# A change to a kernel

A Trainium2 kernel in Tile. Each change is traced through the code before it is run; then its result is given, and at the end why.

## The inputs

From the reference program:

~~~python
D_MODEL = 1024
BATCH = 1
SEQ = 1024
DEPTH = 1
DEC_BATCH = 8
DEC_SEQ = 8
PAST_LEN = 4096
PAGE_SIZE = 128
GDN_DK = 128
GDN_DV = 128
GDN_HEADS = D_MODEL // GDN_DV
GDN_KEY_DIM = GDN_HEADS * GDN_DK
GDN_VAL_DIM = GDN_HEADS * GDN_DV
CONV_WIDTH = 4
CONV_DIM = 2 * GDN_KEY_DIM + GDN_VAL_DIM
GDN_CHUNK = 64
SWA_HD = 64
SWA_HEADS = D_MODEL // SWA_HD
SWA_KV_HEADS = SWA_HEADS // 4
SWA_GROUP = SWA_HEADS // SWA_KV_HEADS
SWA_Q_DIM = SWA_HEADS * SWA_HD
SWA_KV_DIM = SWA_KV_HEADS * SWA_HD
WINDOW = 128
D_FF = 4 * D_MODEL
PLE_DIM = 256
EPS = 1e-6
IN_DIM = CONV_DIM + GDN_VAL_DIM + 2 * GDN_HEADS + SWA_Q_DIM + 2 * SWA_KV_DIM + 2 * D_MODEL
kernel_name = 'hybrid_gdn_swa_decoder_step'
_drawn_inputs = setup_inputs
def setup_inputs(seed: int = 0) -> dict:
    key = jax.random.key(seed)
    ks = jax.random.split(key, 32)
    f32 = jnp.float32
    nrm = lambda k, shape, s: jax.random.normal(k, shape, f32) * s
    dt = jnp.exp(jax.random.uniform(ks[10], (DEPTH, GDN_HEADS), f32, np.log(1e-3), np.log(1e-1)))
    return {
        'x_prompt': nrm(ks[0], (BATCH, SEQ, D_MODEL), 1.0),
        'x_sample': nrm(ks[1], (DEC_BATCH, DEC_SEQ, D_MODEL), 1.0),
        'cache_conv': nrm(ks[2], (DEPTH, DEC_BATCH, CONV_WIDTH - 1, CONV_DIM), 1.0),
        'state_gdn': nrm(ks[3], (DEPTH, DEC_BATCH, GDN_HEADS, GDN_DK, GDN_DV), 0.1),
        'cache_swa_k': nrm(ks[4], (DEPTH, DEC_BATCH, WINDOW, SWA_KV_HEADS, SWA_HD), 1.0),
        'cache_swa_v': nrm(ks[5], (DEPTH, DEC_BATCH, WINDOW, SWA_KV_HEADS, SWA_HD), 1.0),
        'p_prompt': nrm(ks[6], (DEPTH, BATCH, SEQ, PLE_DIM), 1.0),
        'p_sample': nrm(ks[7], (DEPTH, DEC_BATCH, DEC_SEQ, PLE_DIM), 1.0),
        'norm_mix': 1.0 + nrm(ks[8], (DEPTH, D_MODEL), 0.1),
        'w_in': nrm(ks[9], (DEPTH, D_MODEL, IN_DIM), D_MODEL ** -0.5),
        'conv_w': nrm(ks[11], (DEPTH, CONV_WIDTH, CONV_DIM), 0.5),
        'a_log': jnp.log(jax.random.uniform(ks[12], (DEPTH, GDN_HEADS), f32, 1.0, 16.0)),
        'dt_bias': dt + jnp.log(-jnp.expm1(-dt)),
        'gdn_norm': 1.0 + nrm(ks[13], (DEPTH, GDN_DV), 0.1),
        'q_norm': 1.0 + nrm(ks[14], (DEPTH, SWA_HD), 0.1),
        'k_norm': 1.0 + nrm(ks[15], (DEPTH, SWA_HD), 0.1),
        'attn_sinks': nrm(ks[16], (DEPTH, SWA_HEADS), 0.5),
        'w_out': nrm(ks[17], (DEPTH, D_MODEL, D_MODEL), D_MODEL ** -0.5),
        'norm_ffn': 1.0 + nrm(ks[18], (DEPTH, D_MODEL), 0.1),
        'w_up': nrm(ks[19], (DEPTH, D_MODEL, D_FF), D_MODEL ** -0.5),
        'w_down': nrm(ks[20], (DEPTH, D_FF, D_MODEL), D_FF ** -0.5),
        'norm_ple': 1.0 + nrm(ks[21], (DEPTH, D_MODEL), 0.1),
        'w_ple_gate': nrm(ks[22], (DEPTH, D_MODEL, D_MODEL), D_MODEL ** -0.5),
        'w_ple_proj': nrm(ks[23], (DEPTH, PLE_DIM, D_MODEL), PLE_DIM ** -0.5),
    }
def setup_inputs(seed=0):
    import zlib
    import numpy as np
    out = dict(_drawn_inputs(seed))
    spreads = {}
    factors = {'q_norm': 4.546, 'attn_sinks': 12.356, 'norm_ple': 4.475}
    for name, (base, spread) in spreads.items():
        noise = np.random.default_rng([zlib.crc32(name.encode()), seed]).standard_normal(out[name].shape)
        drawn = base * np.exp(spread * noise) if base else spread * noise
        out[name] = __import__('jax').numpy.asarray(drawn.astype(out[name].dtype))
    for name, factor in factors.items():
        out[name] = (out[name] * factor).astype(out[name].dtype)
    return out
~~~

## The kernel

This version passes the check below. Parts that the changes do not touch are left out, as marked.

~~~python
from contextlib import ExitStack
import numpy as np
import concourse.bass as bass
import concourse.tile as tile
from concourse import mybir
from concourse._compat import with_exitstack
F32 = mybir.dt.float32
F32R = mybir.dt.float32r
AF = mybir.ActivationFunctionType
ALU = mybir.AluOpType
AX = mybir.AxisListType
PSUM = bass.MemoryType.PSUM
DRAM = bass.MemoryType.DRAM
P = 128
NP = 1024
NS = 64
T = NP + NS
NB = 8
KT = 8
H = 8
CH = ((0, 384), (384, 384), (768, 320))
RAWW = 3 + NP + NB * 11
CONVW = RAWW - 3
EPS = 1e-6
NEG = -1e30
NUP = 32
MS = 72
# ... lines 28 to 32 left out
def hybrid_layer(ctx: ExitStack, tc: tile.TileContext, d):
    nc = tc.nc
    act = nc.scalar.activation
    tt = nc.vector.tensor_tensor
    ts = nc.vector.tensor_scalar
    stt = nc.vector.scalar_tensor_tensor
    mm = nc.tensor.matmul
    dma = nc.sync.dma_start
    cp = ctx.enter_context(tc.tile_pool(name="cp", bufs=1))
    wp = ctx.enter_context(tc.tile_pool(name="wp", bufs=2))
    xp = ctx.enter_context(tc.tile_pool(name="xp", bufs=8))
    sm = ctx.enter_context(tc.tile_pool(name="sm", bufs=2))
    dr = ctx.enter_context(tc.tile_pool(name="dr", bufs=1, space=DRAM))
    pg = ctx.enter_context(tc.tile_pool(name="pg", bufs=3, space=PSUM))
# ... lines 47 to 49 left out
    def pool(stack, name, bufs=1, **kw):
        return stack.enter_context(tc.tile_pool(name=name, bufs=bufs, reuse_waits="tile", **kw))
# ... lines 52 to 58 left out
    def const(name, shape):
        t = cp.tile(shape, F32, name=name, tag=name)
        late.append((t, d[name]))
        return t
    cst = const("cst", [P, 5, P])
    ident, tri, half, ones, maskq = (cst[:, i] for i in range(5))
# ... lines 65 to 71 stand in the diff
    self32 = const("sel32", [P, 4])
    vec = cp.tile([P, 32], F32, name="vec")
    late.append((vec, d["vec"].broadcast_to([P, 32])))
    alog, dtb, sinks = vec[:, 0:8], vec[:, 8:16], vec[:, 16:32]
    pwr = cp.tile([P, 64], F32, name="pwr")
    nc.vector.memset(pwr, -0.5)
    sel = cp.tile([P, 4], F32R, name="sel")
    gn05, qn8 = cp.tile([P, 1], F32, name="gn05"), cp.tile([P, 1], F32, name="qn8")
    nsink = cp.tile([P, 16], F32, name="nsink")
    def load_constants():
        for t, src in late:
            dma(t, src)
        act(sel, self32, AF.Copy)
        ts(out=gn05, in0=par[:, 24:25], scalar1=0.5, scalar2=None, op0=ALU.mult)
# ... lines 86 to 92 stand in the diff
        if b == NUP // 4 - 1:
            ple_order = len(order)
            order += [(d["wpp"][u], 1024) for u in range(2)]
        order += [(d["wdn"][b, u], 1024) for u in range(4)]
    order += [(d["wpg"][f], 1024) for f in range(KT)]
    wst = dict(raw=[], split=[], used=0, narrow=None)
    def w_load():
        if len(wst["raw"]) < len(order):
            src, n = order[len(wst["raw"])]
            raw = wp.tile([P, 1024], F32, name="wr", tag="wr", bufs=3)
            dma(raw[:, :n], src)
            wst["raw"].append((raw, n))
    def w_split():
        i = len(wst["split"])
        if i < len(order):
            raw, n = wst["raw"][i]
            if n == 128:
                hi, lo = wst["narrow"], None
                rv = raw[:, :n].rearrange("p (k m) -> p k m", m=16)
                both = hi.rearrange("p (k m) -> p k m", m=32)
                hv, lv = both[:, :, 0:16], both[:, :, 16:32]
            else:
                if 0 <= i - ple_order < 2:
                    hi, lo = (xp.tile([P, T], F32R, name=z, tag=t)[:, :1024] for z, t in (("wph", "xh"), ("wpl", "xl")))
                else:
                    hi = wp.tile([P, 1024], F32R, name="wh", tag="wh")
# ... lines 119 to 125 stand in the diff
        wst["used"] += 1
        while len(wst["raw"]) < min(i + 3, len(order)):
            w_load()
        while len(wst["split"]) < min(i + 2, len(order)):
            w_split()
        return wst["split"][i]
    def gemm(wcol, M, rhs, evac, inter=False):
        for _ in gemm_steps(wcol, M, rhs, evac, inter):
            pass
    side = []
    def flush():
        while side:
            side.pop(0)()
    def gemm_steps(wcol, M, rhs, evac, inter=False):
        n = len(rhs)
        def part(ps, k, c0, w):
            a, b = wcol(k)
            h, l = rhs[k]
            mm(ps[:M, :w], a, h[:, c0 : c0 + w], start=(k == 0), stop=False)
            mm(ps[:M, :w], a, l[:, c0 : c0 + w], start=False, stop=False)
            mm(ps[:M, :w], b, h[:, c0 : c0 + w], start=False, stop=(k == n - 1))
            if side:
                side.pop(0)()
        def bank():
            return pg.tile([P, 512], F32, name="ps", tag="ps")
# ... lines 151 to 158 left out
        for c0, w in CH:
# ... lines 160 to 164 left out
    def tile_steps(rhs, evac, M=P, inter=False):
        hi, lo = next_w()
        yield from gemm_steps(lambda k: (hi[:, k * M : k * M + M], lo[:, k * M : k * M + M]), M, rhs, evac, inter)
    def gemm_tile(rhs, evac, M=P, inter=False):
        for _ in tile_steps(rhs, evac, M, inter):
            pass
    def split_scaled(src, hi, lo, scale):
        act(hi, src, AF.Copy, scale=scale)
        stt(out=lo, in0=src, scalar=scale, in1=hi.bitcast(F32), op0=ALU.mult, op1=ALU.subtract)
    def col_rsqrt(sqs, selcols, M, mul, add, rb, np_):
        rows = rb[:M]
# ... lines 176 to 181 left out
        for c0, w in CH:
            sq = sqs(c0, w)
            hi = np_.tile([P, 384], F32R, name="nhi", tag="nhi", bufs=2)[:, :w]
            lo = np_.tile([P, 384], F32R, name="nlo", tag="nlo", bufs=2)[:, :w]
            act(hi, sq, AF.Copy)
            nc.gpsimd.tensor_tensor(lo, sq, hi.bitcast(F32), ALU.subtract)
            yield
            if prev:
                total(*prev)
            prev = (c0, w, hi, lo)
        yield
        total(*prev)
        n = 64 * M
        comp = sm.tile([P, 17], F32, name="comp", tag="comp")
        dma(comp[:n], rows)
        nc.gpsimd.tensor_scalar(out=comp[:n], in0=comp[:n], scalar1=mul, scalar2=add, op0=ALU.mult, op1=ALU.add)
        nc.gpsimd.tensor_tensor(comp[:n], comp[:n], pwr[:n, :17], ALU.pow)
        dd = dr.tile([M, T], F32, name="rsd", tag=f"rsd{M}", bufs=3)
        dma(dd.rearrange("m (p s) -> (m p) s", s=17), comp[:n])
# ... lines 201 to 210 stand in the diff
            mm(ps[:m, c : c + 1], acc[:, c * P : c * P + m], ones[:, 0:1], start=True, stop=True)
        for m, cs in ((P, slice(0, full)), (w - full * P, slice(full, n))):
            if m:
                ts(out=comp[:m, cs], in0=ps[:m, cs], scalar1=mul, scalar2=add, op0=ALU.mult, op1=ALU.add)
                nc.gpsimd.tensor_tensor(comp[:m, cs], comp[:m, cs], pwr[:m, cs], ALU.pow)
        ps = pst()
        for c in range(n):
            m = min(P, w - c * P)
# ... lines 219 to 226 stand in the diff
            rsqrt_pe(acc[:, c0 : c0 + w], c0, w, mul, add, rb, np_)
    def squares(src, np_):
        def f(c0, w):
            t = np_.tile([P, 384], F32, name="nsq", tag="nsq", bufs=2)[:, :w]
            act(t, src[:, c0 : c0 + w], AF.Square)
            return t
        return f
    xs = [(xp.tile([P, T], F32R, name="xh", tag="xh"), xp.tile([P, T], F32R, name="xl", tag="xl")) for _ in range(KT)]
    ectx = ctx.enter_context(ExitStack())
# ... lines 236 to 256 stand in the diff
        yield from tile_steps(xs, conv_raw(f, raw))
        return conv_rest(f, raw, cvp, dst)
    def conv_rest(f, raw, cvp, dst):
        rs = raw[:, 3 + NP :].rearrange("p (b t) -> p b t", t=11)
        nc.gpsimd.tensor_copy(cstate[:, f, 0:3], raw[:, NP : NP + 3])
        nc.gpsimd.tensor_copy(cstate[:, f, 3:27].rearrange("p (b t) -> p b t", t=3), rs[:, :, 8:11])
        c = cvp.tile([P, RAWW], F32, name="cacc", tag="cacc", bufs=2)
        cc = c[:, :CONVW]
        act(cc, raw[:, 0:CONVW], AF.Copy, scale=cw[:, f, 0:1])
        for j in range(1, 4):
            stt(out=cc, in0=raw[:, j : j + CONVW], scalar=cw[:, f, j : j + 1], in1=cc, op0=ALU.mult, op1=ALU.add)
        th = raw
        act(th[:, :CONVW], cc, AF.Tanh, scale=0.5)
        v = lambda z: z[:, NP + 3 : RAWW].rearrange("p (b t) -> p b t", t=11)[:, :, 0:8]
        if callable(dst):
            dst = dst()
        if dst is None:
            sg = cvp.tile([P, NS], F32, name="sg", tag="sg", bufs=2)
            stt(out=sg.rearrange("p (b t) -> p b t", t=8), in0=v(th), scalar=1.0, in1=v(c), op0=ALU.add, op1=ALU.mult)
            stt(out=c[:, :NP], in0=th[:, :NP], scalar=1.0, in1=c[:, :NP], op0=ALU.add, op1=ALU.mult)
            return c, sg
# ... lines 278 to 346 stand in the diff
        small(n, 64) for n in ("gc", "ngc", "egl", "ekd", "emid", "gex", "nre", "wsc", "egls"))
    gcs, ngcs, ekds, gexs, nres = (small(n, 8, NS) for n in ("gcs", "ngcs", "ekds", "gexs", "nres"))
    beta, betas = small("beta", 64), small("betas", 8, NS)
    xts = small("xts", H * NS + MS - NS)
# ... lines 351 to 353 left out
    qs = mp.tile([64, NB, 4, 4, 8], F32, name="qs")
# ... lines 355 to 357 left out
    rq, rqs = mp.tile([P, 8, 2, 8], F32, name="rq"), mp.tile([P, NB], F32, name="rqs")
    kctx = ctx.enter_context(ExitStack())
    sv = pool(kctx, "sv")
    k1 = kctx.enter_context(ExitStack())
    kp = pool(k1, "kp", 2)
    def tmp(name, n, parts=P):
# ... lines 364 to 380 stand in the diff
        e, s, s2, q = (lg4[:ntok, i, :n] for i in range(4))
        stt(out=e, in0=a, scalar=-1.0, in1=a, op0=ALU.mult, op1=ALU.min)
        act(e, e, AF.Exp)
        ts(out=s, in0=e, scalar1=2.0, scalar2=None, op0=ALU.add)
        nc.vector.reciprocal(s, s)
        tt(s, s, e, ALU.mult)
        tt(s2, s, s, ALU.mult)
        ts(out=q, in0=s2, scalar1=1.0 / 17, scalar2=None, op0=ALU.mult)
        for k in (15, 13, 11, 9, 7, 5, 3):
            stt(out=q, in0=q, scalar=1.0 / k, in1=s2, op0=ALU.add, op1=ALU.mult)
        stt(out=q, in0=q, scalar=1.0, in1=s, op0=ALU.add, op1=ALU.mult)
        ts(out=a, in0=a, scalar1=0.0, scalar2=None, op0=ALU.max)
        stt(out=a, in0=q, scalar=2.0, in1=a, op0=ALU.mult, op1=ALU.add)
        g = tmp("g" + sfx, n, ntok)
        stt(out=v3(g), in0=v3(a), scalar=-1.0, in1=bc(ea), op0=ALU.mult, op1=ALU.mult)
        return g
# ... lines 397 to 406 stand in the diff
    mm(pc[:, 128:192], half, g, start=True, stop=True)
    act(gc, pc[:, 0:64], AF.Copy)
    ts(out=ngc, in0=gc, scalar1=-1.0, scalar2=None, op0=ALU.mult)
    act(egl, pc[:, 64:128], AF.Exp)
    tt(ekd, pc[:, 64:128], gc, ALU.subtract)
    act(ekd, ekd, AF.Exp)
    act(gex, gc, AF.Exp)
    tt(emid[0:64], pc[0:64, 128:192], gc[0:64], ALU.subtract)
    stt(out=emid[64:128], in0=pc[64:128, 128:192], scalar=-1.0, in1=gc[64:128], op0=ALU.mult, op1=ALU.add)
# ... lines 416 to 418 left out
    tt(gbs.rearrange("p (h b) -> p h b", b=NB), gs[:, :, None].broadcast_to([NS, H, NB]),
       bsel[:, None, :].broadcast_to([NS, H, NB]), ALU.mult)
    mm(pc[:NS, 0:8], tris, gs, start=True, stop=True)
    mm(pc[:NS, 8:16], blks, gs, start=True, stop=True)
# ... lines 423 to 431 left out
    pt = pst()
# ... lines 433 to 455 left out
    def tok_major(src, samp, dst, scale, then=None):
# ... lines 457 to 464 left out
        pt = pst()
# ... lines 466 to 476 left out
    def key_rows(h, kT):
        dma(kTd[h], kT[:, :T])
        E = kp.tile([P, T], F32, name="E", tag="E")
# ... lines 480 to 502 left out
    def key_products(h, kT, E):
        kk = kp.tile([P, 8, P], F32, name="kk", tag="kk", bufs=1)
        for hf in range(2):
            ps = psc()
            for c in range(4):
                o = (hf * 4 + c) * P
                mm(ps[:, c * P : c * P + P], kT[:, o : o + P], kT[:, o : o + P], start=True, stop=True)
            tt(kk[:, hf * 4 : hf * 4 + 4].rearrange("p c f -> p (c f)"), ps, E[:, hf * 512 : hf * 512 + 512], ALU.mult)
            act(kk[64:128, hf * 4 : hf * 4 + 4, 0:64], ps[64:128].rearrange("p (c f) -> p c f", f=P)[:, :, 0:64], AF.Copy)
        for hf in range(2):
            r = slice(hf * 64, hf * 64 + 64)
            dma(kkL[hf, h].rearrange("c j i -> j c i"), kk[r, :, r])
        dma(kkB[h], kk[64:128, :, 0:64])
        if h % 4 == 3:
            for hf in range(2):
                o = hf * 64 + (h - 3) * 8
                dma(LT[o : o + 32], kkL[hf, h - 3 : h + 1].rearrange("h c j i -> (h c) j i"))
        ps = pst()
        mm(ps[:MS, :NS], kT[:, NP : NP + MS], kT[:, NP:T], start=True, stop=True)
        act(kks[:, h * NS : h * NS + NS], ps[:NS, :NS], AF.Copy)
    feat = []
    def feature_steps():
        t = ep.tile([P, T], F32, name="tg", tag="tg")
        feat.append(t)
        yield from tile_steps(xs, evac_to(t))
    def key_tile():
        kT = kp.tile([P, NP + MS], F32, name="kT", tag="kT")
        nc.gpsimd.memset(kT[:, T:], 0.0)
# ... lines 531 to 546 stand in the diff
        except StopIteration as e:
            kT = e.value
    k1.close()
    xd = dr.tile([64, 64, 64], F32, name="xd")
    xtd = dr.tile([P, 64, 64], F32, name="xtd")
    xsd = dr.tile([NS, 8, 8], F32, name="xsd")
    kksd = dr.tile([NS, H, 8], F32, name="kksd")
    def prep_sample(L, rk):
        gl, bl = gbsol[:, 0:8], gbsol[:, 8:16]
        ts(out=rk, in0=L.rearrange("p i j -> p (i j)")[:, 0:64:9], scalar1=4 * EPS, scalar2=None, op0=ALU.add)
        nc.gpsimd.tensor_tensor(rk, rk, pwr[:NS, 0:8], ALU.pow)
        yield
        br = sv.tile([P, 8], F32, name="br8", tag="br8")[:NS]
        stt(out=br, in0=rk, scalar=-1.0, in1=bl, op0=ALU.mult, op1=ALU.mult)
        dec, msk = (sv.tile([P, 64], F32, name=z, tag=z)[:NS].rearrange("p (i j) -> p i j", j=8) for z in ("dec8", "msk8"))
        dma(msk, d["msks"].broadcast_to([NS, 64]).rearrange("p (i j) -> p i j", j=8))
# ... lines 563 to 580 left out
        pt = pst()
# ... lines 582 to 586 left out
        stt(out=br, in0=rk, scalar=-1.0, in1=bsol, op0=ALU.mult, op1=ALU.mult)
        tt(beta, beta, rkt, ALU.mult)
        stt(out=nre, in0=rkt, scalar=-1.0, in1=gex, op0=ALU.mult, op1=ALU.mult)
# ... lines 590 to 604 left out
        for n, _ in enumerate(steps):
# ... lines 606 to 647 left out
        pt = pst()
        nc.tensor.transpose(pt[:NS, 0:8], rr, ident[:8, :8])
        stt(out=nres, in0=pt[:NS, 0:8], scalar=-1.0, in1=gexs, op0=ALU.mult, op1=ALU.mult)
        yield
    def advance(g, n=1):
        for _ in range(n):
# ... lines 654 to 659 left out
    qsd = dr.tile([8, P, NP], F32, name="qsd")
    k2 = kctx.enter_context(ExitStack())
    qp = pool(k2, "qp", 2)
    def head_norm(src, w):
        rb = qp.tile([P, T], F32, name="rb", tag="rb")
        yield from col_rsqrt(squares(src, qp), sel[:, 2:4], 2, 1.0 / 64, EPS, rb, qp)
        stt(out=src, in0=src, scalar=w, in1=rb, op0=ALU.mult, op1=ALU.mult)
# ... lines 667 to 674 left out
    def swa_v(i, vf):
        yield
# ... lines 677 to 682 left out
    def swa_q(j):
        t = qp.tile([P, T], F32, name="qf", tag="qf", bufs=3)
        sqs = []
        def evac(c0, w, ps):
            n = min(w, NP - c0)
            act(t[:, c0 : c0 + n], ps[:, :n], AF.Copy, scale=qn8)
            sq = qp.tile([P, 384], F32, name="qsq", tag="qsq", bufs=4)
            act(sq[:, :n], ps[:, :n], AF.Square)
# ... lines 691 to 698 stand in the diff
            for c0, n, sq in sqs:
                for c in range(n // P):
                    b = c0 // P + c
                    side.append(lambda b=b, s=sq[:, c * P : c * P + P]: mm(ln[:, b * 2 : b * 2 + 2], s, self32[:, 2:4],
# ... lines 703 to 716 stand in the diff
        act(sq, flat, AF.Square)
        ts(out=flat, in0=flat, scalar1=qn8[0:64], scalar2=None, op0=ALU.mult)
        yield
        ln = psc()
        for b in range(NB):
            mm(ln[:, b : b + 1], sq[:, b * P : b * P + P], ones[0:64, 0:1], start=True, stop=True)
        inverse_lengths(rqs, ln[:, :NB])
    running = []
    def step_all():
        for g in list(running):
            try:
                next(g)
# ... lines 729 to 731 left out
    for n in range(10):
        if n < 2:
            t = qp.tile([P, T], F32, name="qf", tag="qf", bufs=3)
            evac, then = evac_to(t), (swa_v if n else swa_k)(1, t)
        else:
            evac, then = swa_q(n - 2)
        for _ in tile_steps(xs, evac):
# ... lines 739 to 750 left out
    sl = pool(sctx, "sl")
    sp = pool(sctx, "sp", 2)
    obs = sl.tile([P, KT, NS], F32, name="obs")
    tgs = sp.tile([P, KT, NS], F32, name="tgs", bufs=1)
    dend = dr.tile([8, 2, NP], F32, name="dend")
    def swa_keys(kv):
        p_ = sl if kv % 2 else sp
        hi = p_.tile([P, NP], F32R, name="khi", tag="khi", bufs=1)
        lo = p_.tile([P, NP], F32R, name="klo", tag="klo", bufs=1)
        raw = lo.bitcast(F32)
        for o in (0, 64):
            dma(raw[o : o + 64], khd[kv])
        act(hi, raw, AF.Copy)
# ... lines 764 to 779 stand in the diff
            self.j = j
            self.qst = swa_queries(j)
            self.keys = pairs[j - 1].keys if j % 2 else swa_keys(j // 2)
            self.tab = sp.tile([P, 2, 2 * P], F32, name="tab", tag="tab")
            dma(self.tab, d["tab"][j])
    pairs, gates = [], []
    def scores(n):
        j, qb = divmod(n, 8)
        p = pairs[j]
        khi, klo = p.keys
        if qb == 0:
            p.nm = sp.tile([P, 2, 8], F32, name="nm", tag="nm")
            p.su = sp.tile([P, 2, 8], F32, name="su", tag="su")
        nk = 2 * P if qb else P
        k0 = (qb - 1) * P if qb else 0
        c0 = 2 * P - nk
# ... lines 796 to 800 left out
        pr = sp.tile([P, 2, 2 * P], F32, name="pr", tag="pr", bufs=3)
# ... lines 802 to 806 left out
        stt(out=nmq, in0=nmq, scalar=-1.0, in1=nsink[:, 2 * j : 2 * j + 2], op0=ALU.mult, op1=ALU.min)
        for e in range(2):
            act(pr[:, e, c0:], pr[:, e, c0:], AF.Exp, bias=p.nm[:, e, qb : qb + 1], accum_out=p.su[:, e, qb : qb + 1])
        p.pr = p.pr + [pr] if qb else [pr]
        if qb == 4 and j < 7:
            pairs.append(Pair(j + 1))
    def spread(n):
        j, qb = divmod(n, 8)
        p = pairs[j]
        pt = pst().rearrange("p (s e n) -> p s e n", s=2, e=2)
# ... lines 817 to 820 left out
        pT = sp.tile([P, 2, 2, P], F32, name="pTs", tag="pTs", bufs=4)
        act(pT[:, s0:], pt[:, s0:], AF.Copy)
        p.pT = p.pT + [pT] if qb else [pT]
# ... lines 824 to 829 left out
    def values(n):
# ... lines 831 to 835 left out
        c0 = (j // 2 % 2) * 64
# ... lines 837 to 841 left out
        tg = gates[j]
# ... lines 843 to 868 left out
    def swa_sample():
# ... lines 870 to 876 left out
        pr = sl.tile([P, 2 * P], F32, name="prs", bufs=1)
        nc.gpsimd.memset(pr[:, P + NS :], 0.0)
        for b in range(NB):
# ... lines 880 to 892 left out
            pk = pr[:, : P + NS]
# ... lines 894 to 906 left out
            pT = sl.tile([P, 2 * P], F32, name="pTsb", tag="pTsb", bufs=1)
# ... lines 908 to 910 left out
            for i in range(2):
                for c, v in enumerate((cv, vss)):
                    for e in range(2):
                        kv = 2 * i + e
                        mm(po[e * 64 : e * 64 + 64, i * 32 : i * 32 + 32], v[:, kv], pT[:, c * P + kv * 32 : c * P + kv * 32 + 32],
# ... lines 916 to 921 left out
            yield
    sample = swa_sample()
    vts = [(sl if i else sp).tile([P, 8, P], F32, name="vt2", tag="vt2", bufs=1) for i in range(2)]
    for i in range(2):
        dma(vts[i], vtd[i].rearrange("p (c f) -> p c f", f=P))
    pairs.append(Pair(0))
    steps = attend()
# ... lines 929 to 935 stand in the diff
            def step(n=n):
                if n >= 6:
                    next(steps, None)
                if n >= 45 and n % 6 == 1:
                    next(sample, None)
            side.append(step)
        gate_tile(j)
    flush()
    for _ in steps:
        pass
    advance(sample, 100)
    stt(out=obs, in0=tgs, scalar=1.0, in1=obs, op0=ALU.add, op1=ALU.mult)
    dma(obd[:, :, NP:T].rearrange("j p t -> p j t"), obs)
    for b in range(NB):
# ... lines 950 to 954 left out
    gp = pool(actx, "gp")
# ... lines 956 to 961 left out
    def gdn_head(h, prev):
        G = lambda name, shape, bufs=1, dt=F32: gp.tile(shape, dt, name=name, tag=name, bufs=bufs)
        hs = slice(h * 8, h * 8 + 8)
        kT = G("gkT", [P, NP + MS], 2)
# ... lines 966 to 986 left out
        qst = conv_steps(h, gp, q)
# ... lines 988 to 990 left out
        for _ in qst:
# ... lines 992 to 1001 left out
        ps = pst()
# ... lines 1003 to 1014 left out
        pt = psn()
        nc.tensor.transpose(pt[:NS, :P], q[:, NP:T], ident)
        act(pt[:NS, :P], pt[:NS, :P], AF.Square, accum_out=ssq[:NS, 8:9])
        for w, cs in ((P, slice(0, 8)), (NS, slice(8, 9))):
            nc.gpsimd.tensor_scalar(out=ssq[:w, cs], in0=ssq[:w, cs], scalar1=EPS * P, scalar2=4 * EPS * EPS * P,
                                    op0=ALU.mult, op1=ALU.add)
        sh = [64, 8, 64]
        nc.gpsimd.tensor_tensor(bl, bl, wsc[64:128, hs][:, :, None].broadcast_to(sh), ALU.mult)
# ... lines 1023 to 1025 left out
        wv = gp.tile([64, 8, 64], F32, name="wv", tag="wv")
        tt(wv, pw[:64].rearrange("p (c n) -> p c n", n=64), wsc[0:64, hs][:, :, None].broadcast_to(sh), ALU.mult)
        pw = pst()
        for c in range(8):
            mm(pw[:64, c * 64 : c * 64 + 64], x11[:, c], wv[:, c], start=True, stop=True)
        tt(xt[0:64, :, 64:128], pw[:64].rearrange("p (c n) -> p c n", n=64),
           beta[0:64, hs][:, :, None].broadcast_to(sh), ALU.mult)
        nc.gpsimd.tensor_tensor(kt, kt, ekd[:, hs][:, :, None].broadcast_to([P, 8, P]), ALU.mult)
# ... lines 1034 to 1045 stand in the diff
            nc.vector.tensor_copy(kq_data[:, :, a], z[:, NP:T].rearrange("p (g j t) -> p g j t", g=2, t=8))
        pq = psc()
        def key_states():
            for j in range(4):
                for g in range(2):
# ... lines 1051 to 1054 left out
        side.append(key_states)
        zst = tile_steps(xs, evac_z)
        for _ in range(2):
            next(zst)
# ... lines 1059 to 1070 left out
            r = gp.tile([P, P], F32, name="rs", tag="rs")
# ... lines 1072 to 1139 left out
        for _ in zst:
# ... lines 1141 to 1167 left out
    def split_mix(m, chunks):
        hi = xp.tile([P, T], F32R, name="mh", tag="xh")
        lo = xp.tile([P, T], F32R, name="ml", tag="xl")
        for c0, w in chunks:
# ... lines 1172 to 1176 left out
        m = gp.tile([P, RAWW if tag in ("raw", "cacc") else T], F32, name=tag, tag=tag, bufs=2)[:, :T]
# ... lines 1178 to 1184 left out
    def B(dt=F32, w=T):
        return tp.tile([P, w], dt, name="B", tag="B", bufs=2)
    hT = [bp.tile([P, T], F32, name=f"h{f}") for f in range(KT)]
    acc = bp.tile([P, T], F32, name="acc")
    def pair(f):
        if f < 5:
            return (bp.tile([P, T], F32R, name=f"ph{f}", tag=f"ph{f}"), bp.tile([P, T], F32R, name=f"pl{f}", tag=f"pl{f}"))
        return xp.tile([P, T], F32R, name="xh", tag="xh"), xp.tile([P, T], F32R, name="xl", tag="xl")
    def next_operand(f, w):
        hi, lo = pair(f)
        split_scaled(hT[f], hi, lo, w[:, f : f + 1])
        sq = B()
# ... lines 1197 to 1201 left out
    for f in range(KT):
        xr = B()
        dma(xr, d["xT"][f])
        def evac(c0, w, ps):
            hc, xc_ = hT[f][:, c0 : c0 + w], xr[:, c0 : c0 + w]
            if f:
                stt(out=hc, in0=ps[:, :w], scalar=0.5, in1=xc_, op0=ALU.mult, op1=ALU.add)
            else:
                act(hc, ps[:, :w], AF.Copy, scale=0.5)
                tt(hc, hc, xc_, ALU.add)
        gemm_tile(ms, evac, inter=(f == 0))
        hs_.append(next_operand(f, n_ffn))
    rb2 = bp.tile([P, T], F32, name="rb2")
    col_rsqrt_pe(acc, 1.0 / 1024, EPS, rb2, tp)
    for blk in range(NUP // 4):
        hid = []
        for j in range(4):
            hi = xp.tile([P, T], F32R, name="uh", tag="xh")
            lo = xp.tile([P, T], F32R, name="ul", tag="xl")
            def evac(c0, w, ps):
                t = tp.tile([P, 384], F32, name="ut", tag="ut")[:, :w]
                s = tp.tile([P, 384], F32, name="us", tag="us", bufs=2)[:, :w]
                stt(out=t, in0=ps[:, :w], scalar=0.0, in1=rb2[:, c0 : c0 + w], op0=ALU.max, op1=ALU.mult)
                act(s, t, AF.Square)
                act(hi[:, c0 : c0 + w], s, AF.Copy)
                tt(lo[:, c0 : c0 + w], s, hi[:, c0 : c0 + w].bitcast(F32), ALU.subtract)
            gemm_tile(hs_, evac, inter=(blk + j == 0))
            hid.append((hi, lo))
        last = blk == NUP // 4 - 1
# ... lines 1231 to 1246 stand in the diff
                    hc = hT[f][:, c0 : c0 + w]
                    tt(hc, hc, ps[:, :w], ALU.add)
                gemm(lambda k: (wh[:, k * 256 + j * P : k * 256 + j * P + P], wl[:, k * 256 + j * P : k * 256 + j * P + P]),
                     P, hid, evac)
                if last:
                    hs_.append(next_operand(f, n_ple))
    def ple(f):
        res = []
        for i, (c0, w) in enumerate(CH):
            ps = pst() if i == 2 else psc()
            for k, (h_, l_) in enumerate(prhs):
# ... lines 1258 to 1261 left out
            res.append(ps)
# ... lines 1263 to 1265 left out
    for f in range(KT):
        pr = dict(zip((c0 for c0, _ in CH), ple(f) if f else first))
        def evac(c0, w, ps):
            t = tp.tile([P, 384], F32, name="ut", tag="ut")[:, :w]
            tt(t, ps[:, :w], rb2[:, c0 : c0 + w], ALU.mult)
            act(t, t, AF.Tanh, scale=0.5)
            stt(out=t, in0=t, scalar=1.0, in1=pr[c0][:, :w], op0=ALU.add, op1=ALU.mult)
            hc = hT[f][:, c0 : c0 + w]
            stt(out=hc, in0=t, scalar=0.5, in1=hc, op0=ALU.mult, op1=ALU.add)
            dma(d["o_y"][f, :, c0 : c0 + w], hc)
        gemm_tile(hs_, evac, inter=(f == 0))
# ... lines 1277 to 1312 left out
def arrange(x_prompt, x_sample, cache_conv, state_gdn, cache_swa_k, cache_swa_v, p_prompt, p_sample, norm_mix, w_in,
            conv_w, a_log, dt_bias, gdn_norm, q_norm, k_norm, attn_sinks, w_out, norm_ffn, w_up, w_down, norm_ple,
            w_ple_gate, w_ple_proj):
    c = np.ascontiguousarray
    cols = lambda a, b: np.concatenate([a.reshape(NP, -1), b.reshape(NS, -1)], 0).T
    def wtiles(w, n):
        K, F = w.shape
        return c(w.reshape(K // P, P, F // n, n).transpose(2, 1, 0, 3)).reshape(F // n, P, (K // P) * n)
    w = w_in[0]
    wl = np.concatenate([w[:, :4096], w[:, 4112:]], 1)
    vecs = lambda v: v[0].reshape(-1, P).T
    dn = w_down[0].reshape(8, 4, P, 4, 256).transpose(0, 3, 2, 1, 4)
    par = np.concatenate([vecs(norm_mix), vecs(norm_ffn), vecs(norm_ple), gdn_norm[0][:, None],
                          np.tile(q_norm[0], 2)[:, None], np.tile(k_norm[0], 2)[:, None]], 1)
    a = dict(
        xT=c(cols(x_prompt, x_sample)).reshape(KT, P, T),
        pT=c(cols(p_prompt[0], p_sample[0])).reshape(2, P, T),
# ... lines 1330 to 1336 stand in the diff
        ck=c(cache_swa_k[0].transpose(0, 3, 2, 1)), cv=c(cache_swa_v[0]),
        ckn=c(cache_swa_k[0].reshape(NB, P, 256)), cvn=c(cache_swa_v[0].reshape(NB, P, 256)),
    )
    a.update(shape_constants())
    return a
OUTS = dict(
    o_y=(KT, P, T), o_conv=(P, 24, 27), o_gp=(H, P, P), o_gs=(H, P, NB, P), o_kp=(2, P, P), o_ks=(2, P, NS),
    o_vp=(P, 2, P), o_vs=(NS, 2, P), o_ksc=(NB, 120, 256), o_vsc=(NB, 120, 256),
)
def results(r):
    c = np.ascontiguousarray
    y = r["o_y"].reshape(1024, T).T
    cs = r["o_conv"].transpose(2, 1, 0).reshape(27, 3072)
    ks = r["o_ks"].reshape(256, NB, 8).transpose(1, 2, 0)
    vs = r["o_vs"].reshape(NB, 8, 256)
# ... lines 1352 to 1370 left out
~~~

## The check

Each version is built for the chip and then run in the instruction-level simulator with its race detector on. The run must end, and the outputs must be finite and agree with the reference within bounds. A version can fail by a data race, a semaphore race, a deadlock, NaN or inf, wrong values, a read of memory that it has not written, or a refusal by the build. The simulator fills memory that was never written with NaN and refuses most reads of bytes that still belong to an earlier tile. Tile gives a tile its slot at its first write; tiles of one tag take their slots in the order in which the code first writes them, while other ready work may be reordered; a deadlock over slots is found when the kernel is built.

## Change 1, to the kernel above

~~~diff
--- before.py
+++ after.py
@@ -65,7 +65,7 @@
     c64 = const("c64", [NS, 200])
     tris, blks, maskqs = (c64[:, i * 64 : i * 64 + 64] for i in range(3))
     bsel = c64[:, 192:200]
-    par = const("par", [P, 27])
+    par = cp.tile([P, 27], F32, name="par", tag="par")
     n_mix, n_ffn, n_ple = par[:, 0:8], par[:, 8:16], par[:, 16:24]
     kn = par[:, 26:27]
     cw = const("cw", [P, 24, 4])
@@ -86,7 +86,7 @@
         ts(out=qn8, in0=par[:, 25:26], scalar1=0.125, scalar2=None, op0=ALU.mult)
         ts(out=nsink, in0=sinks, scalar1=-1.0, scalar2=None, op0=ALU.mult)
     order = [(d["win"][f], 1024) for f in WIN_ORDER]
-    order.insert(2, (d["wba"], 128))
+    order.insert(0, (d["wba"], 128))
     order += [(d["wout"][f], 1024) for f in range(KT)]
     for b in range(NUP // 4):
         order += [(d["wup"][4 * b + j], 1024) for j in range(4)]
@@ -119,7 +119,7 @@
                     lo = wp.tile([P, 1024], F32R, name="wl", tag="wl")
                 rv, hv, lv = raw[:, :n], hi[:, :n], lo[:, :n]
             act(hv, rv, AF.Copy)
-            (nc.gpsimd if i > 1 else nc.vector).tensor_tensor(lv, rv, hv.bitcast(F32), ALU.subtract)
+            (nc.gpsimd if i > 2 else nc.vector).tensor_tensor(lv, rv, hv.bitcast(F32), ALU.subtract)
             wst["split"].append((hi, lo))
     def next_w():
         i = wst["used"]
@@ -201,10 +201,11 @@
         g = P // M
         for m in range(M):
             dma(rb[m * g : m * g + g], dd[m : m + 1, :].broadcast_to([g, T]))
-    def rsqrt_pe(acc, c0, w, mul, add, rb, np_):
+    def rsqrt_pe(acc, c0, w, mul, add, rb, np_, comp=None):
         n = (w + P - 1) // P
         ps = psn()
-        comp = sm.tile([P, 4], F32, name="rcomp", tag="rcomp")
+        if comp is None:
+            comp = sm.tile([P, 4], F32, name="rcomp", tag="rcomp")
         full = w // P
         for c in range(n):
             m = min(P, w - c * P)
@@ -219,8 +220,6 @@
             dg = np_.tile([P, P], F32, name="dg", tag="dg", bufs=2)
             ts(out=dg[:m, :m], in0=ident[:m, :m], scalar1=comp[:m, c : c + 1], scalar2=None, op0=ALU.mult)
             mm(ps[:, c * P : c * P + m], ones[:m], dg[:m, :m], start=True, stop=True)
-        if rb is None:
-            return ps
         act(rb[:, c0 : c0 + w], ps[:, :w], AF.Copy)
     def col_rsqrt_pe(acc, mul, add, rb, np_):
         for c0, w in CH:
@@ -236,21 +235,25 @@
     ep = pool(ectx, "ep", 2, side="right")
     actx = ctx.enter_context(ExitStack())
     lp = pool(actx, "lp")
-    cache = lp.tile([P, 24, NB, 3], F32, name="cache")
     cstate = lp.tile([P, 24, 27], F32, name="cstate")
+    rsb = lp.tile([P, T], F32, name="rsb")
+    rst, rst2 = lp.tile([P, 9], F32, name="rst"), lp.tile([P, 8], F32, name="rst2")
+    def scaled(dst, ps, c0, w):
+        tt(dst, ps, rsb[:, c0 : c0 + w], ALU.mult)
     def evac_to(dst):
         def f(c0, w, ps):
-            act(dst[:, c0 : c0 + w], ps[:, :w], AF.Copy)
+            scaled(dst[:, c0 : c0 + w], ps[:, :w], c0, w)
         return f
     def conv_raw(f, raw):
         rs = raw[:, 3 + NP :].rearrange("p (b t) -> p b t", t=11)
         nc.gpsimd.memset(raw[:, 0:3], 0.0)
-        nc.gpsimd.tensor_copy(rs[:, :, 0:3], cache[:, f])
+        nc.gpsimd.tensor_copy(rs[:, :, 0:3], cstate[:, f, 3:27].rearrange("p (b t) -> p b t", t=3))
         def evac(c0, w, ps):
             n = min(w, NP - c0)
-            act(raw[:, 3 + c0 : 3 + c0 + n], ps[:, :n], AF.Copy)
+            scaled(raw[:, 3 + c0 : 3 + c0 + n], ps[:, :n], c0, n)
             if n < w:
-                act(rs[:, :, 3:11], ps[:, n:w].rearrange("p (b t) -> p b t", t=8), AF.Copy)
+                v = lambda z: z.rearrange("p (b t) -> p b t", t=8)
+                tt(rs[:, :, 3:11], v(ps[:, n:w]), v(rsb[:, NP:T]), ALU.mult)
         return evac
     def conv_steps(f, cvp, dst):
         raw = cvp.tile([P, RAWW], F32, name="raw", tag="raw", bufs=2)
@@ -278,69 +281,62 @@
         stt(out=dst[:, :NP], in0=th[:, :NP], scalar=1.0, in1=c[:, :NP], op0=ALU.add, op1=ALU.mult)
         stt(out=dst[:, NP:T].rearrange("p (b t) -> p b t", t=8), in0=v(th), scalar=1.0, in1=v(c), op0=ALU.add, op1=ALU.mult)
         return dst
-    ba = ep.tile([P, T], F32, name="ba", tag="qraw", bufs=1)[:32]
-    raw0 = [ep.tile([P, RAWW], F32, name="raw0", tag="tg") for _ in range(2)]
+    raw0, ba = (ep.tile([P, RAWW], F32, name=z, tag="tg") for z in ("raw0", "ba"))
+    ba = ba[:32, :T]
     with ExitStack() as st:
         pp = pool(st, "pp", 2)
         wst["narrow"] = pp.tile([P, 256], F32R, name="wn", bufs=1)
         x_in = [pp.tile([P, KT, w], F32, name=f"xc{i}", bufs=1) for i, (_, w) in enumerate(CH)]
-        for i, (c0, w) in enumerate(CH):
-            for k in (0, 4):
-                dma(x_in[i][:, k : k + 4], d["xT"][k : k + 4, :, c0 : c0 + w].rearrange("k p t -> p k t"))
-            if i == 0:
-                load_constants()
+        halves = [(i, k) for i in range(3) for k in (0, 4)]
+        def x_load(i, k):
+            c0, w = CH[i]
+            dma(x_in[i][:, k : k + 4], d["xT"][k : k + 4, :, c0 : c0 + w].rearrange("k p t -> p k t"))
+        x_load(0, 0)
+        dma(par, d["par"])
+        w_load()
+        x_load(0, 4)
+        w_load()
+        load_constants()
+        for n, (i, k) in enumerate(halves[2:]):
+            x_load(i, k)
+            if n == 1:
                 w_load()
-            else:
-                w_load()
-        dma(cache, d["cachec"])
-        def x_norm(i):
+        dma(cstate, d["cachec"])
+        def x_parts(i):
             c0, w = CH[i]
             x = x_in[i]
+            for k in range(KT):
+                hi, lo = (z[:, c0 : c0 + w] for z in xs[k])
+                nk = n_mix[:, k : k + 1]
+                act(hi, x[:, k], AF.Copy, scale=nk)
+                stt(out=lo, in0=x[:, k], scalar=nk, in1=hi.bitcast(F32), op0=ALU.mult, op1=ALU.subtract)
+        def x_roots(i):
+            c0, w = CH[i]
             sq = pp.tile([P, KT, 384], F32, name="xsq", tag="xsq", bufs=2)[:, :, :w]
             for k in (0, 4):
-                act(sq[:, k : k + 4], x[:, k : k + 4], AF.Square)
+                act(sq[:, k : k + 4], x_in[i][:, k : k + 4], AF.Square)
             n = 4
             while n:
                 tt(sq[:, 0:n], sq[:, 0:n], sq[:, n : 2 * n], ALU.add)
                 n //= 2
-            rs = rsqrt_pe(sq[:, 0], c0, w, 1.0 / 1024, EPS, None, pp)
-            yield
+            rsqrt_pe(sq[:, 0], c0, w, 1.0 / 1024, EPS, rsb, pp, rst[:, c0 // P :])
+        def logits(i):
+            c0, w = CH[i]
+            ps = pg.tile([P, 512], F32, name="ps", tag="ps")
             for k in range(KT):
-                hi, lo = (z[:, c0 : c0 + w] for z in xs[k])
-                stt(out=x[:, k], in0=x[:, k], scalar=n_mix[:, k : k + 1], in1=rs[:, :w], op0=ALU.mult, op1=ALU.mult)
-                act(hi, x[:, k], AF.Copy)
-                (nc.vector if k % 4 == 0 else nc.gpsimd).tensor_tensor(lo, x[:, k], hi.bitcast(F32), ALU.subtract)
-            yield
-        n0, n1, n2 = (x_norm(i) for i in range(3))
-        next(n0)
-        w_split()
-        evacs = [conv_raw(8 + h, raw0[h]) for h in range(2)]
-        keys, (wb, _) = [next_w() for _ in range(2)], next_w()
-        next(n0)
-        def turn(i):
-            c0, w = CH[i]
-            c = slice(c0, c0 + w)
-            pk = [pg.tile([P, 512], F32, name="ps", tag="ps") for _ in range(2)]
-            pb = pg.tile([P, 512], F32, name="ps", tag="ps")
-            for k in range(KT):
-                x_h, x_l = (z[:, c] for z in xs[k])
-                for ps, (hi, lo) in zip(pk, keys):
-                    a, b = (z[:, k * P : k * P + P] for z in (hi, lo))
-                    mm(ps[:, :w], a, x_h, start=(k == 0), stop=False)
-                    mm(ps[:, :w], a, x_l, start=False, stop=False)
-                    mm(ps[:, :w], b, x_h, start=False, stop=(k == KT - 1))
-                for j, z in enumerate((x_h, x_l)):
-                    mm(pb[:32, :w], wb[:, k * 32 : k * 32 + 32], z, start=(k + j == 0), stop=(k + j == KT))
-            act(ba[:, c], pb[:32, :w], AF.Copy)
-            for f, ps in zip(evacs, pk):
-                f(c0, w, ps)
-        turn(0)
-        next(n1)
-        next(n1)
-        turn(1)
-        next(n2)
-        next(n2)
-        turn(2)
+                for j, z in enumerate(xs[k]):
+                    mm(ps[:32, :w], wb[:, k * 32 : k * 32 + 32], z[:, c0 : c0 + w], start=(k + j == 0), stop=(k + j == KT))
+            act(ba[:, c0 : c0 + w], ps[:32, :w], AF.Copy)
+        wb, _ = next_w()
+        st8 = tile_steps(xs, conv_raw(8, raw0))
+        for i in range(3):
+            x_parts(i)
+            logits(i)
+            if i:
+                x_roots(i - 1)
+            next(st8)
+        x_roots(2)
+        nc.gpsimd.tensor_tensor(rst2, rst[:, 0:8], rst[:, 0:8], ALU.mult)
     def small(name, n, parts=P, **kw):
         return lp.tile([parts, n], F32, name=name, tag=name, **kw)
     gc, ngc, egl, ekd, emid, gex, nre, wsc, egls = (
@@ -364,17 +360,19 @@
         return sv.tile([parts, n], F32, name=name, tag=name)
     ea = tmp("ea", 8)
     act(ea, alog, AF.Exp)
-    def gates_tm(pt, nch, ntok, beta, sfx):
+    def gates_tm(pt, nch, ntok, rt, beta, sfx):
         n = H * nch
         lg = sm.tile([P, 2, 64], F32, name="lg", tag="lg")
         b, a = lg[:ntok, 0, :n], lg[:ntok, 1, :n]
         v3 = lambda z: z.rearrange("p (h c) -> p h c", c=nch)
         bc = lambda z: z[:ntok, :, None].broadcast_to([ntok, H, nch])
         part = lambda o: pt[:, :, o : o + 8].rearrange("p c h -> p h c")
-        nc.vector.tensor_copy(v3(b), part(0))
-        tt(v3(b), part(16), v3(b), ALU.add)
-        tt(v3(a), part(8), bc(dtb), ALU.add)
-        tt(v3(a), part(24), v3(a), ALU.add)
+        rt = rt[:, None, :].broadcast_to([ntok, H, nch])
+        for z, o in ((b, 0), (a, 8)):
+            nc.vector.tensor_copy(v3(z), part(o))
+            tt(v3(z), part(o + 16), v3(z), ALU.add)
+            tt(v3(z), v3(z), rt, ALU.mult)
+        tt(v3(a), v3(a), bc(dtb), ALU.add)
         act(beta, b, AF.Tanh, scale=0.5)
         ts(out=beta, in0=beta, scalar1=1.0, scalar2=0.5, op0=ALU.add, op1=ALU.mult)
         lg4 = sm.tile([P, 4, 64], F32, name="lg4", tag="lg4")
@@ -397,10 +395,10 @@
     pt = pst()
     for c in range(8):
         nc.tensor.transpose(pt[:, c * 32 : c * 32 + 32], ba[:, c * P : c * P + P], ident[:32, :32])
-    g = gates_tm(pt[:, :256].rearrange("p (c f) -> p c f", f=32), 8, P, beta, "")
+    g = gates_tm(pt[:, :256].rearrange("p (c f) -> p c f", f=32), 8, P, rst[:, 0:8], beta, "")
     pt = pst()
     nc.tensor.transpose(pt[:NS, :32], ba[:, NP:T], ident[:32, :32])
-    gs = gates_tm(pt[:NS, :32].rearrange("p (c f) -> p c f", f=32), 1, NS, betas, "s")
+    gs = gates_tm(pt[:NS, :32].rearrange("p (c f) -> p c f", f=32), 1, NS, rst[:NS, 8:9], betas, "s")
     pc = pst()
     mm(pc[:, 0:64], tri, g, start=True, stop=True)
     mm(pc[:, 64:128], ones, g, start=True, stop=True)
@@ -531,16 +529,17 @@
         return kT
     todo = []
     for h in range(H + 2):
-        if h > 1:
+        if h:
             st = conv_steps(8 + h, kp, key_tile) if h < H else feature_steps()
             next(st)
             next(st)
-            key_products(*todo.pop(0))
+            if h > 1:
+                key_products(*todo.pop(0))
             next(st)
         if 0 < h <= H:
             todo.append((h - 1, kT, key_rows(h - 1, kT)))
-        if h < 2:
-            kT = conv_rest(8 + h, raw0[h], kp, key_tile)
+        if h == 0:
+            kT = conv_rest(8, raw0, kp, key_tile)
             continue
         try:
             next(st)
@@ -691,8 +690,8 @@
             sqs.append((c0, n, sq))
             if n < w:
                 for e in range(2):
-                    act(qs[:, :, j // 2, (2 * j) % 4 + e], ps[e * 64 : e * 64 + 64, n:w].rearrange("p (b t) -> p b t", t=8),
-                        AF.Copy)
+                    v = lambda z: z[e * 64 : e * 64 + 64].rearrange("p (b t) -> p b t", t=8)
+                    tt(qs[:, :, j // 2, (2 * j) % 4 + e], v(ps[:, n:w]), v(rsb[:, NP:T]), ALU.mult)
         def then():
             ln = psc()
             dma(qsd[j], t[:, :NP])
@@ -703,14 +702,19 @@
                                                                            start=True, stop=True))
             yield
             flush()
-            inverse_lengths(rq[:, j], ln[:, :16].rearrange("p (b e) -> p e b", e=2))
+            rows = lambda z: z[:, None, 0:8].broadcast_to([P, 2, 8])
+            inverse_lengths(rq[:, j], ln[:, :16].rearrange("p (b e) -> p e b", e=2), rows(rst2), rows(rst))
         return evac, then()
-    def inverse_lengths(dst, sums):
+    def inverse_lengths(dst, sums, r2=None, r1=None):
         n = int(np.prod(dst.shape[1:]))
         act(dst, sums, AF.Copy, scale=1.0 / 64)
         d2 = dst if len(dst.shape) == 2 else dst.rearrange("p e b -> p (e b)")
+        if r1 is not None:
+            nc.gpsimd.tensor_tensor(dst, dst, r2, ALU.mult)
         nc.gpsimd.tensor_scalar(out=d2, in0=d2, scalar1=EPS, scalar2=None, op0=ALU.add)
         nc.gpsimd.tensor_tensor(d2, d2, pwr[:, :n], ALU.pow)
+        if r1 is not None:
+            nc.gpsimd.tensor_tensor(dst, dst, r1, ALU.mult)
     def swa_qs():
         flat = qs.rearrange("p b k g t -> p (b k g t)")
         sq = qp.tile([64, NB * P], F32, name="qf", tag="qf", bufs=3)
@@ -764,16 +768,15 @@
         tt(lo, raw, hi.bitcast(F32), ALU.subtract)
         return hi, lo
     def swa_queries(j):
-        qst = []
-        qf = ep.tile([P, NP], F32, name="qraw", tag="qraw", bufs=1)
-        dma(qf, qsd[j])
-        for e in range(2):
-            s = slice(e * 64, e * 64 + 64)
-            o = slice(64 - e * 64, 128 - e * 64)
-            q = (sl if j % 2 else sp).tile([P, NP], F32R, name="qst", tag="qst", bufs=2)
-            act(q[s], qf[s], AF.Copy)
-            (nc.gpsimd if j or e else nc.vector).tensor_tensor(q[o], qf[s], q[s].bitcast(F32), ALU.subtract)
-            qst.append(q)
+        qst = [(sl if j % 2 else sp).tile([P, NP], F32R, name="qst", tag="qst", bufs=2) for _ in range(2)]
+        for c in (slice(0, 512), slice(512, NP)):
+            qf = ep.tile([P, 512], F32, name="qraw", tag="qraw", bufs=1)
+            dma(qf, qsd[j, :, c])
+            for e, q in enumerate(qst):
+                s = slice(e * 64, e * 64 + 64)
+                o = slice(64 - e * 64, 128 - e * 64)
+                act(q[s, c], qf[s], AF.Copy)
+                (nc.gpsimd if j or e else nc.vector).tensor_tensor(q[o, c], qf[s], q[s, c].bitcast(F32), ALU.subtract)
         return qst
     class Pair:
         def __init__(self, j):
@@ -929,7 +932,11 @@
     def gate_tile(j):
         tg = ep.tile([P, T], F32, name="tg", tag="tg")
         gates.append(tg)
-        gemm_tile(xs, lambda c0, w, ps: act(tg[:, c0 : c0 + w], ps[:, :w], AF.Tanh, scale=0.5))
+        def evac(c0, w, ps):
+            t = tg[:, c0 : c0 + w]
+            scaled(t, ps[:, :w], c0, w)
+            act(t, t, AF.Tanh, scale=0.5)
+        gemm_tile(xs, evac)
         nc.gpsimd.tensor_copy(tgs[:, j], tg[:, NP:T])
     for j in range(8):
         for n in range(24 * j, 24 * j + 24):
@@ -1034,12 +1041,15 @@
         ts(out=kts, in0=kts, scalar1=ekds[:, h : h + 1], scalar2=None, op0=ALU.mult)
         gt = G("gt", [P, T], 2)
         def evac_z(c0, w, ps):
-            th = gp.tile([P, 384], F32, name="th", tag="th", bufs=2)[:, :w]
-            act(th, ps[:, :w], AF.Tanh, scale=0.5)
-            stt(out=gt[:, c0 : c0 + w], in0=th, scalar=1.0, in1=ps[:, :w], op0=ALU.add, op1=ALU.mult)
+            th = gp.tile([P, 384], F32, name="th", tag="th")[:, :w]
+            z = gt[:, c0 : c0 + w]
+            scaled(z, ps[:, :w], c0, w)
+            act(th, z, AF.Tanh, scale=0.5)
+            stt(out=z, in0=th, scalar=1.0, in1=z, op0=ALU.add, op1=ALU.mult)
         def evac_ga(c0, w, ps):
-            th = gp.tile([P, 384], F32, name="th", tag="th", bufs=2)[:, :w]
-            act(th, ps[:, :w], AF.Tanh, scale=0.5)
+            th = gp.tile([P, 384], F32, name="th", tag="th")[:, :w]
+            scaled(th, ps[:, :w], c0, w)
+            act(th, th, AF.Tanh, scale=0.5)
             g_ = gt[:, c0 : c0 + w]
             stt(out=g_, in0=th, scalar=1.0, in1=g_, op0=ALU.add, op1=ALU.mult)
         for a, z in enumerate((kT, q)):
@@ -1231,16 +1241,17 @@
         if last:
             hs_ = []
             wpl, prhs = [next_w() for _ in range(2)], []
-            for k in range(2):
-                pr = B()
-                dma(pr, d["pT"][k])
-                hi = xp.tile([P, T], F32R, name="pph", tag="xh")
-                lo = xp.tile([P, T], F32R, name="ppl", tag="xl")
-                act(hi, pr, AF.Copy)
-                tt(lo, pr, hi.bitcast(F32), ALU.subtract)
-                prhs.append((hi, lo))
         for u in range(4):
             wh, wl = next_w()
+            if last and u == 2:
+                for k in range(2):
+                    pr = B()
+                    dma(pr, d["pT"][k])
+                    hi = xp.tile([P, T], F32R, name="pph", tag="xh")
+                    lo = xp.tile([P, T], F32R, name="ppl", tag="xl")
+                    act(hi, pr, AF.Copy)
+                    tt(lo, pr, hi.bitcast(F32), ALU.subtract)
+                    prhs.append((hi, lo))
             for j in range(2):
                 f = 2 * u + j
                 def evac(c0, w, ps):
@@ -1330,7 +1341,7 @@
         win=wtiles(wl, P), wba=wtiles(w[:, 4096:4112], 16)[0], wout=wtiles(w_out[0], P), wup=wtiles(w_up[0], P),
         wdn=c(dn).reshape(8, 4, P, 1024), wpg=wtiles(w_ple_gate[0], P), wpp=wtiles(w_ple_proj[0], 512),
         par=c(par), cw=c(conv_w[0].reshape(4, 24, P).transpose(2, 1, 0)),
-        cachec=c(cache_conv[0].reshape(NB, 3, 24, P).transpose(3, 2, 0, 1)),
+        cachec=c(np.pad(cache_conv[0].reshape(NB * 3, 24, P).transpose(2, 1, 0), ((0, 0), (0, 0), (3, 0)))),
         vec=c(np.concatenate([a_log[0], dt_bias[0], attn_sinks[0]])[None]),
         sinkc=c(np.repeat(attn_sinks[0], 8)[:, None]),
         s0=c(state_gdn[0].transpose(1, 2, 0, 3)),
~~~

### Trace

1. The hunks, in order.
 - `par` leaves `late` and gets its own DMA.
 - `wba` moves to index 0 of `order`, and the vector/gpsimd switch moves to `i > 2`.
 - `rsqrt_pe` gains `comp`, and its `rb is None` return goes.
 - `cache` becomes `cstate`. New tiles are `rsb` [P,1088], `rst` [P,9] and `rst2` [P,8]. Projection evacuations multiply by `rsb`.
 - `raw0` is now one tile, and `ba` shares tag `tg` with it. The prologue becomes `x_parts`, `logits`, `x_roots` and a generator `st8`.
 - `gates_tm` takes `rt`.
 - The key loop starts conv generators at h=1.
 - `swa_q` and `inverse_lengths` use `rst` and `rst2`. `swa_queries` halves `qraw`.
 - `gate_tile`, `evac_z` and `evac_ga` are scaled.
 - The `pph`/`ppl` loads move to u==2. `cachec` is padded.

2. Is `par` loaded before use? `dma(par, d["par"])` comes before `load_constants()`, whose `ts(... par[:, 24:25] ...)` reads it, and before `x_parts`, which reads `n_mix`. That closes.

3. Weight order. Three `w_load()` calls fill the three `wr` slots with wba, tile 0 and tile 1. `wb, _ = next_w()` has i=0 and splits entries 0 and 1. Entry 0 has n=128 and goes to `wst["narrow"]`, which is allocated before it. The first `next(st8)` reaches `next_w` with i=1: it loads entry 3 into the slot of entry 0, already split, then splits entry 2 into the second `wh`. `ple_order = len(order)` is taken after the insert, so it includes the shift.

4. `rsqrt_pe` with `comp=rst[:, c0 // P:]`. Chunk 0 writes columns 0..2 and chunk 384 writes 3..5. Chunk 768 has w=320, full=2, n=3: columns 6 and 7 on 128 rows, column 8 on 64. `rst2` reads columns 0..7, all written, and the sample gates read `rst[:NS, 8:9]`, written. The other caller, `col_rsqrt_pe`, passes a real `rb`, so removing the early return harms nobody.

5. `cstate` as the cache. The host reshapes to (24 tokens, 24, P), transposes to [P, 24, 24] and pads three in front, giving [P,24,27]. `conv_raw` reads `cstate[:, f, 3:27]` when the generator for f starts. `conv_rest` for the same f overwrites it afterwards. Each f is read once before its own overwrite.

6. The prologue generator: how many yields does `tile_steps` give, and does every `evac` run? Lines 160 to 164, the body of the chunk loop, are left out. The key loop bounds the count: `next(st)` is called unguarded three times, and a fourth call in `try: next(st)` must raise StopIteration, since only then is `kT = e.value` set. So a conv generator yields exactly three times over the three chunks of `CH`, and `next_w` and `gemm_steps` add nothing printed before the loop. A single loop body serves all three chunks, so each evacuation lies either before its yield or after it.

7. Suppose the evacuation follows the yield. Loop i=0: `x_parts(0)`, `logits(0)`, `next(st8)` issues chunk 0's matmuls and stops. i=1: `x_roots(0)` writes `rsb[:, 0:384]`, then `next(st8)` evacuates chunk 0 and issues chunk 1. i=2: `x_roots(1)`, then chunk 1 is evacuated and chunk 2 issued, stopping at the third yield. This placement is the one that fits `x_roots(i - 1)` standing before `next(st8)`. Afterwards come `x_roots(2)` and the `rst2` product. Is there a fourth resume? `st8` is a new name, so unchanged left-out lines cannot resume it, and no other added line mentions it. The generator is dropped, and `evac(768, 320, ps)` never runs.

8. What that leaves unwritten. For chunk 768, n = min(320, 256) = 256, so the missing writes are `raw[:, 771:1027]` and `rs[:, :, 3:11]` for the 64 sample tokens. The other writers of `raw0` are the memset of 0:3, the copy into `rs[:, :, 0:3]`, and chunks 0 and 1, covering 3:771. Then at h=0 `kT = conv_rest(8, raw0, kp, key_tile)` runs. Its first lines read `raw[:, NP : NP + 3]`, columns 1024..1026, and `rs[:, :, 8:11]`, none written. `act(cc, raw[:, 0:CONVW], ...)` then reads the whole width.

9. Suppose instead the evacuation precedes the yield. Then the first `next(st8)` runs `scaled(...)` on `rsb[:, 0:384]` while `x_roots(0)` comes only in trip i=1. `rsb` has no writer before that. So this reading also ends in a read of memory never written. The old code had no such gap: `turn(i)` called `f(c0, w, ps)` directly for each of its three chunks.

10. Remaining places.
 - `ba` and `raw0` are two `tg` tiles for two buffers. The feature tiles reuse them later, after `conv_rest` and the transposes.
 - `inverse_lengths`: `dst` [P,2,8] meets `rows(rst2)` of the same shape, in SBUF, so gpsimd is legal. The mean square times r² plus EPS, to the -0.5, times r, is right for unscaled q.
 - `swa_queries` fills both column halves of every `q`: rows `s` by act, rows `o` by subtraction.
 - The moved `pph`/`ppl` still follow `wph`/`wpl` and precede f=5's `xh` pair in writing order, so that tag's sequence is unchanged.
 - Of the two tensor inputs of `scaled`, only `ps` is in PSUM, which the vector engine allows.

11. Weighing. The lost resume of `st8` is certain on every schedule, and both placements of the hidden yield lead to bytes read without a writer. The first such read is in `conv_rest` at h=0 (or at `rsb`). Being NaN-filled, the bytes would also spread NaN into `o_conv` and the keys, but the unwritten read comes first. The forecast is a failure by reading never-written memory.

Verdict before the run: it reads memory that it has not written, or goes out of bounds (chance of passing: 4 in 100).

### Result

The version read memory that it had not written, or went out of bounds.

~~~text
RuntimeError: Attempt to read data for sbuf tensor rsb_116 (id: 34) accessed memory that's uninitialized
~~~

## Trying a fix

Step 9 found it: the message's `rsb_116` is `rsb`, likely read by `scaled` in the first `next(st8)`, before `x_roots(0)`. The added `x_roots(i - 1)` lags one chunk. Each chunk needs its `x_roots` written before its resume; three resumes then suffice, so step 8's gap likely vanishes.

~~~diff
--- before.py
+++ after.py
@@ -333,8 +333,6 @@
             x_parts(i)
             logits(i)
-            if i:
-                x_roots(i - 1)
+            x_roots(i)
             next(st8)
-        x_roots(2)
         nc.gpsimd.tensor_tensor(rst2, rst[:, 0:8], rst[:, 0:8], ALU.mult)
     def small(name, n, parts=P, **kw):
~~~

`x_roots(i)` writes exactly the `rsb` columns that chunk i's evacuation reads, including the sample columns in chunk 2, and `rst` is complete before `rst2`. No tile is added, and the order within each tag stays the same. The remaining risk is the left-out loop body: an evacuation after the yield would still lose chunk 2, but the message speaks against that. A later fault in the many other hunks may also have been hidden. Chance of passing: 86 in 100.

The patched version passed the check.

The run confirms the order: with `x_roots(i)` ahead of `next(st8)` the check passes, though the patched version was not run on a chip. It cures the fault and gives up only the one-chunk lag between `logits` and `x_roots`. "the order within each tag stays the same" guesses at `psn`, whose definition is not printed.

## Why change 1 failed

The rule comes from the simulator: a vector `tensor_tensor` such as the one in `scaled` may not read bytes never written. Before the change, both `next(n0)` calls preceded `turn(0)`, and the scale was already in the operands, so no evacuation read it.

A chip (not run) would be harmed too: by the code, the first key tile would be scaled by whatever bytes SBUF held. Tile would only order the later write after the early read.

The trace in hindsight. Step 9 named the true cause as one of two placements, while steps 7 and 11 leaned on the wrong one. Step 7, "This placement is the one that fits", is false: evacuation precedes the yield, because lines 160 to 164 are left out but only that placement reads `rsb` before its writer, as the message reports. Its "`evac(768, 320, ps)` never runs" follows from that placement and falls with it: the third resume runs it. Step 8, "none written", fails with it. Step 11, "The lost resume of `st8` is certain on every schedule", is false: the patched version also resumes `st8` only three times and passes, so the resume was not missing. "The first such read is in `conv_rest`" is false; the alternative in its bracket, "(or at `rsb`)", is the true one. Steps 6 to 9 rested on left-out lines, and step 6 rightly left both placements open. The check shows no fault in the places of step 10, though none was tested alone.

To carry over. When a change makes a generator's evacuation read a new tile, place that tile's writer against each `next()`. Where the yield's position is hidden, test evacuation before the yield as carefully as after it.
